# A change to a kernel

A Trainium2 kernel in raw Bass. Each change is traced through the code before it is run; then its result is given, and at the end why.

## The inputs

From the reference program:

~~~python
D_MODEL = 1024
BATCH = 1
SEQ = 1024
DEPTH = 1
ATTN_HEADS = 8
ATTN_HEAD_DIM = 64
ATTN_V_DIM = 2 * ATTN_HEAD_DIM
ROPE_THETA = 500000.0
ROPE_DIM = ATTN_HEAD_DIM // 4
Q_BLOCK = 128
GMLP_WIDTH = D_MODEL
GMLP_GROUPS = 8
GMLP_GROUP_DIM = GMLP_WIDTH // GMLP_GROUPS
GMLP_CHUNK = 128
PEER_HEADS = 8
PEER_KEYS = 128
PEER_EXPERTS = PEER_KEYS * PEER_KEYS
PEER_TOPK = 16
PEER_QDIM = 256
PEER_HALF = PEER_QDIM // 2
PEER_TOKEN_BLOCK = 128
NORM_EPS = 1e-6
N_MOD = 6
Q_COLS = ATTN_HEADS * 2 * ATTN_HEAD_DIM
K_COLS = ATTN_HEADS * 2 * ATTN_HEAD_DIM
V_COLS = ATTN_HEADS * ATTN_V_DIM
Z_COLS = 2 * GMLP_WIDTH
GATE_COLS = 2 * D_MODEL
IN_COLS = Q_COLS + K_COLS + V_COLS + Z_COLS + GATE_COLS
SPLITS = [Q_COLS, Q_COLS + K_COLS, Q_COLS + K_COLS + V_COLS, Q_COLS + K_COLS + V_COLS + Z_COLS]
kernel_name = "hybrid_diffattn_gmlp_peer_encoder"
~~~

The reference program's inputs, by name, type and shape:

~~~text
x: float32 [1, 1024, 1024]
c: float32 [1, 1024]
positions: int32 [1, 1024]
w_ada: float32 [1, 1024, 6144]
b_ada: float32 [1, 6144]
g_pre_mix: float32 [1, 1024]
g_post_mix: float32 [1, 1024]
w_in: float32 [1, 1024, 7168]
lambda_q1: float32 [1, 64]
lambda_k1: float32 [1, 64]
lambda_q2: float32 [1, 64]
lambda_k2: float32 [1, 64]
g_subln: float32 [1, 128]
w_attn_branch: float32 [1, 1024, 1024]
gmlp_ln_g: float32 [1, 1024]
gmlp_ln_b: float32 [1, 1024]
w_spatial: float32 [1, 8, 128, 128]
b_spatial: float32 [1, 8, 128]
w_gmlp_branch: float32 [1, 1024, 1024]
w_out: float32 [1, 1024, 1024]
g_pre_ffn: float32 [1, 1024]
g_post_ffn: float32 [1, 1024]
w_peer_q: float32 [1, 1024, 2048]
peer_sub_keys: float32 [1, 8, 2, 128, 128]
peer_u: float32 [1, 16384, 1024]
peer_v: float32 [1, 16384, 1024]
~~~

## The kernel

This version passes the check below. Parts that the changes do not touch are left out, as marked.

~~~python
import math
from contextlib import ExitStack
import numpy as np
import concourse.bass as bass
from concourse import mybir
F32 = mybir.dt.float32
F32R = mybir.dt.float32r
F16 = mybir.dt.float16
I32 = mybir.dt.int32
U32 = mybir.dt.uint32
ALU = mybir.AluOpType
ACT = mybir.ActivationFunctionType
AXX = mybir.AxisListType.X
P = 128
T = 1024
D = 1024
KT = D // P
TB = T // P
HALF = 512
HEADS = 8
MAP_DIM = 64
TOPK = 16
SIDES = 2 * HEADS
KEYS = 128
# ... lines 25 to 32 left out
ND = 4
NG = TB - ND
EARLY_DOTS = 160
EARLY_UPS = 64
Q0, K0, V0, ZU0, ZV0, GA0, GG0 = 0, 8, 16, 24, 32, 40, 48
class Layer:
# ... lines 39 to 58 left out
            self.ident = self.sb(c, "ident", [P, P])
# ... lines 60 to 116 left out
    def conditioning(self, x):
# ... lines 118 to 130 left out
        with ExitStack() as s:
# ... lines 132 to 142 left out
            with nc.Block() as block:
                @block.sync
                def _(sp):
                    sp.dma_start(cb[:], a["c"].to_broadcast([P, D])).then_inc(small, 16)
                    sp.dma_start(self.ident[:], a["ident"]).then_inc(small, 16)
# ... lines 148 to 221 left out
    def mean_square(self, name, src, rstd, sq, total=None, summed_before=False):
        nc, ps = self.nc, self.psum
# ... lines 224 to 233 left out
        with ExitStack() as c:
# ... lines 235 to 238 left out
            with nc.Block() as block:
# ... lines 240 to 251 left out
                def _(dve):
# ... lines 253 to 264 left out
                    else:
                        dve.wait_ge(meaned, 1)
                        dve.tensor_scalar(token[:], ps[:, 0, 0:TB], EPS, None, ALU.add).then_inc(eps_added, 1)
# ... lines 268 to 317 left out
        pe.matmul(out, w_hi, x_hi, start=start, stop=False)
        pe.matmul(out, w_hi, x_lo, start=False, stop=False)
        return pe.matmul(out, w_lo, x_hi, start=False, stop=stop)
    def projection(self, name, wt, first, x_hi, x_lo, tiles, act_out=None, dve_out=None, pe_after=None, dve_after=None, pool_program=None,
# ... lines 322 to 331 left out
        with ExitStack() as c:
            raw = self.sb(c, f"{name}_w_raw", [P, 2, D])
            w_hi = self.sb(c, f"{name}_w_hi_t", [P, 2, KT, P], F32R)
            w_lo = self.sb(c, f"{name}_w_lo_t", [P, 2, KT, P], F32R)
# ... lines 336 to 347 left out
            with nc.Block() as block:
# ... lines 349 to 368 left out
                def _(act):
                    def split(j, s):
                        act.wait_ge(loaded[s], j * 8 + (16 - 8 * s))
                        act.wait_ge(product, j + 1)
                        act.activation(flat(w_hi, s), raw[:, s], ACT.Copy).then_inc(w_hi_done, 1)
                    def empty(j, s, own):
                        for i in range(per_tile):
# ... lines 376 to 380 left out
                            act.dma_start(self.u_rows[bass.ds(n + row_base, 1)].rearrange("o p n -> (o p) n"), r_out[:, slot]).then_inc(r_stored[slot], 16)
# ... lines 382 to 394 left out
                def _(dve):
                    dve.sem_inc(w_split, 2)
                    def split(j, s):
                        dve.wait_ge(w_hi_done, j + 1)
                        dve.tensor_tensor(flat(w_lo, s), raw[:, s], flat(w_hi, s).bitcast(F32), ALU.subtract).then_inc(w_split, 1)
# ... lines 400 to 474 left out
    def attention(self, h_hi, h_lo):
        nc, w = self.nc, self.a["w_in"]
        ps = self.psum
        acc = [ps[:, 2 * s:2 * s + 2].rearrange("p b t -> p (b t)") for s in range(2)]
        turned = ps[:, 4:6].rearrange("p b t -> p (b t)")
        o_acc = ps[:, 6]
        job = ps[:, 7]
        KK, QQ, VV = range(3)
# ... lines 483 to 504 left out
        stored = [self.sem(f"att_stored{i}") for i in range(2)]
        with ExitStack() as c:
            raw = self.sb(c, "att_raw", [P, D])
            w_hi = self.sb(c, "att_w_hi_t", [P, 2, KT, P], F32R)
            w_lo = self.sb(c, "att_w_lo_t", [P, 2, KT, P], F32R)
# ... lines 510 to 547 left out
            SPLITS = {0: (QQ, 0), 2: (VV, 0), 4: (KK, 1)}
            with nc.Block() as block:
# ... lines 550 to 559 left out
                def _(act):
                    def split_weights(g, i):
# ... lines 562 to 564 left out
                        act.activation(flat(w_hi, r), raw[:], ACT.Copy).then_inc(w_hi_done, 1)
# ... lines 566 to 596 left out
                    def out(h, half):
                        act.wait_ge(out_summed, h.at(2, half + 2))
                        act.wait_ge(stored[1 - half], h.at(16, 16 + 16 * half))
                        act.activation(o[:], o_acc, ACT.Copy).then_inc(out_copied, 1)
                        act.wait_ge(out_copied, h.at(2, half + 2))
                        act.dma_start(self.o_scr[bass.ds(h.at(1, 0), 1), :, cols(half)].rearrange("o p n -> (o p) n"),
                                      o[:]).then_inc(stored[half], 16)
# ... lines 604 to 639 left out
                def _(dve):
# ... lines 641 to 644 left out
                    def split_weights(g, i):
                        r = g.ring(i)
                        dve.wait_ge(w_hi_done, g.at(3, i + 1))
                        dve.tensor_tensor(flat(w_lo, r), raw[:], flat(w_hi, r).bitcast(F32), ALU.subtract).then_inc(w_split, 1)
# ... lines 649 to 732 left out
                def _(pe):
# ... lines 734 to 738 left out
                    for half in range(2):
                        pe.sem_inc(stored[half], 16)
# ... lines 741 to 810 left out
                def _(pool):
                    for half in range(2):
                        pool.wait_ge(stored[half], 16 * (HEADS + 1))
    def gmlp_and_gates(self, h_hi, h_lo):
        nc, a, ps = self.nc, self.a, self.psum
# ... lines 816 to 820 left out
        stored = [self.sem(f"front_stored{i}") for i in range(2)]
# ... lines 822 to 826 left out
        with ExitStack() as c:
# ... lines 828 to 831 left out
            with ExitStack() as p:
# ... lines 833 to 836 left out
                def to_scratch(func, dst, begin, made_before):
                    def act_out(act, j, s, acc, emptied):
                        own = j - begin
                        act.wait_ge(stored[s], (own + made_before) * 8 + (16 - 8 * s))
                        act.activation(buf[:, s], acc, func).then_inc(emptied, 1)
                        act.wait_ge(emptied, j + 3)
                        act.dma_start(dst[bass.ds(own, 1)].rearrange("o p t -> (o p) t"), buf[:, s]).then_inc(stored[s], 16)
# ... lines 844 to 850 left out
                def gates_dve_out(dve, j, s, acc, emptied):
# ... lines 852 to 854 left out
                    dve.tensor_tensor(products[:, s], ada[:, s], cb[:].unsqueeze(1).to_broadcast([P, 2, D]), ALU.mult).then_inc(multiplied, 1)
# ... lines 856 to 863 left out
                with nc.Block() as block:
                    @block.sync
                    def _(sp):
                        sp.dma_start(cb[:], a["c"].to_broadcast([P, D])).then_inc(c_loaded, 16)
# ... lines 868 to 874 left out
                    def _(pe):
                        for s in range(2):
                            pe.sem_inc(stored[s], 16)
# ... lines 878 to 886 left out
                with nc.Block() as block:
                    @block.sync
                    def _(sp):
                        for s in range(2):
                            sp.wait_ge(stored[s], 16 * ((KT + GATES) // 2 + 1))
# ... lines 892 to 917 left out
    def spatial(self, zv, rstd, w, bias, tables):
        nc, a, ps = self.nc, self.a, self.psum
        G = KT
        turned = [ps[:, 2 * s:2 * s + 2].rearrange("p b t -> p (b t)") for s in range(2)]
# ... lines 922 to 933 left out
        stored = [self.sem(f"spatial_stored{s}") for s in range(2)]
# ... lines 935 to 937 left out
        with ExitStack() as c:
            w_hi = self.sb(c, "sp_w_hi", [P, G, P], F32R)
            w_lo = self.sb(c, "sp_w_lo", [P, G, P], F32R)
# ... lines 941 to 945 left out
            with nc.Block() as block:
                @block.sync
                def _(sp):
                    with sp.Fori(0, G // 2) as it:
# ... lines 950 to 955 left out
                        for s in range(2):
                            sp.wait_ge(gated, ready[s])
                            sp.dma_start(self.sg_scr[bass.ds(at[s], 1)].rearrange("o p t -> (o p) t"), sg[:, s]).then_inc(stored[s], 16)
                    for s in range(2):
                        sp.wait_ge(stored[s], 16 * (G // 2 + 1))
# ... lines 961 to 968 left out
                def _(act):
                    act.wait_ge(tables, 32)
                    act.activation(w_hi[:], w[:], ACT.Copy).then_inc(w_hi_done, 1)
# ... lines 972 to 974 left out
                    def high(j, s):
                        act.wait_ge(v_turned, j + 1)
                        act.wait_ge(mixed, j + 1)
                        act.activation(v_hi[:, s], turned[s], ACT.Copy).then_inc(v_hi_done, 1)
# ... lines 979 to 987 left out
                def _(dve):
# ... lines 989 to 991 left out
                    dve.tensor_tensor(w_lo[:], w[:], w_hi[:].bitcast(F32), ALU.subtract).then_inc(w_split, 1)
                    def norm(j, s):
                        dve.tensor_tensor(v[:, s], zv[:, bass.ds(j, 1)].rearrange("p o t -> p (o t)"), rstd[:], ALU.mult).then_inc(normed, 1)
                    def low(j, s):
                        dve.wait_ge(v_hi_done, j + 1)
                        dve.tensor_tensor(v_lo[:, s], turned[s], v_hi[:, s].bitcast(F32), ALU.subtract).then_inc(v_split, 1)
                    def finish(j, s):
                        dve.wait_ge(mixed, j + 3)
                        dve.wait_ge(stored[s], arrivals(j, s))
                        dve.tensor_tensor(sg[:, s].rearrange("h (c p) -> h c p", p=P), sv[s].rearrange("h (c p) -> h c p", p=P),
                                          bias[:, bass.ds(j, 1)].to_broadcast([P, TB, P]), ALU.add).then_inc(biased, 1)
# ... lines 1003 to 1015 left out
                def _(pe):
                    pe.sem_inc(mixed, 2)
                    for s in range(2):
                        pe.sem_inc(stored[s], 16)
# ... lines 1020 to 1025 left out
                    def mix(j, s):
                        pe.wait_ge(v_split, j + 1)
                        pe.wait_ge(biased, j + 1)
                        for k in range(TB):
                            cols = slice(k * P, (k + 1) * P)
                            wh = w_hi[:, bass.ds(j, 1)].rearrange("q o p -> q (o p)")
                            wl = w_lo[:, bass.ds(j, 1)].rearrange("q o p -> q (o p)")
# ... lines 1033 to 1052 left out
    def head_norm(self, o, hi, lo):
        nc, ps = self.nc, self.psum
# ... lines 1055 to 1065 left out
        with ExitStack() as c:
            sq = self.sb(c, "head_sq", [P, 2, T])
            token = self.sb(c, "head_token", [P, HEADS * TB])
            with nc.Block() as block:
# ... lines 1070 to 1086 left out
                def _(pe):
                    for h in range(HEADS):
                        pe.wait_ge(squared, h + 1)
                        self.square_means(pe, ps[:, 4], sq[:, h % 2], self.ones_head, h * TB).then_inc(meaned, 1)
# ... lines 1091 to 1096 left out
                def _(dve):
                    def diagonals(h):
                        if h >= 2:
                            dve.wait_ge(spread, h - 1)
                        self.to_diagonals(dve, sq[:, h % 2], token[:, h * TB:(h + 1) * TB]).then_inc(on_diag, 1)
                    dve.wait_ge(meaned, HEADS)
                    dve.tensor_scalar(token[:], ps[:, 4, 0:HEADS * TB], EPS, None, ALU.add).then_inc(eps_added, 1)
# ... lines 1104 to 1194 left out
    def add_normed(self, name, y, coef, base_dram, x1, dst_dram, total=None, squares_too=False):
        nc, ps = self.nc, self.psum
# ... lines 1197 to 1199 left out
        stored = self.sem(f"{name}_stored")
        squared = self.sem(f"{name}_x1_squared")
        meaned = self.sem(f"{name}_x1_meaned")
        with ExitStack() as c:
# ... lines 1204 to 1210 left out
            with nc.Block() as block:
                @block.sync
                def _(sp):
                    for k in range(KT):
                        sp.wait_ge(added, k + 1)
                        sp.dma_start(dst_dram[:, k], x1[:, k]).then_inc(stored, 16)
                    sp.wait_ge(stored, 16 * KT)
# ... lines 1218 to 1228 left out
                if squares_too:
# ... lines 1230 to 1237 left out
                    def _(pe):
                        for k in range(KT):
                            pe.wait_ge(squared, k + 1)
                            self.square_means(pe, ps[:, 0], sq[:, k % 2], self.ones_mean, k * TB).then_inc(meaned, 1)
# ... lines 1242 to 1246 left out
    def route(self, h2_hi, h2_lo, lists):
        with ExitStack() as c:
            vals = self.sb(c, "top_vals", [P, TB, SIDES, TOPK])
            idxs = self.sb(c, "top_idxs", [P, TB, SIDES, TOPK], F16)
# ... lines 1251 to 1256 left out
    def token_rows(self, h2_hi, h2_lo):
        nc, ps = self.nc, self.psum
        turned = self.sem("rows_turned")
        copied = self.sem("rows_copied")
        stored = [self.sem(f"rows_stored{s}") for s in range(2)]
        with ExitStack() as c:
            rows = self.sb(c, "h2_rows", [P, 2, D])
            to = [ps[:, 2 * s:2 * s + 2].rearrange("p b t -> p (b t)") for s in range(2)]
            with nc.Block() as block:
                @block.tensor
                def _(pe):
                    for g in range(NG):
                        if g >= 2:
                            pe.wait_ge(copied, g - 1)
                        tok = slice((ND + g) * P, (ND + g + 1) * P)
                        for k in range(KT):
                            at = to[g % 2][:, k * P:(k + 1) * P]
                            pe.matmul(at, h2_hi[:, k, tok].bitcast(F32), self.ident[:], start=True, stop=False)
                            last = pe.matmul(at, h2_lo[:, k, tok].bitcast(F32), self.ident[:], start=False, stop=True)
                        last.then_inc(turned, 1)
                @block.scalar
                def _(act):
                    for g in range(NG):
                        act.wait_ge(turned, g + 1)
                        if g >= 2:
                            act.wait_ge(stored[g % 2], 16 * (g // 2))
                        act.activation(rows[:, g % 2], to[g % 2], ACT.Copy).then_inc(copied, 1)
                        act.wait_ge(copied, g + 1)
                        act.dma_start(self.h2_scr[g], rows[:, g % 2]).then_inc(stored[g % 2], 16)
                    for s in range(2):
                        act.wait_ge(stored[s], 16 * (NG // 2))
    def side_tops(self, h2_hi, h2_lo, vals, idxs):
        nc, a, ps = self.nc, self.a, self.psum
# ... lines 1290 to 1297 left out
        NTOPS = 5 * TB + 2
        with ExitStack() as c:
# ... lines 1300 to 1316 left out
            work = self.sb(c, "rq_work", [P, TB, KEYS])
            top_v = self.sb(c, "rq_top_v", [P, TB, TOPK])
            top_i = self.sb(c, "rq_top_i", [P, TB, TOPK], U32)
# ... lines 1320 to 1326 left out
            def top(dve, j, s):
# ... lines 1328 to 1336 left out
                for b in range(TB):
                    done(dve.max(top_v[:, b, 0:8], score[s][:, b]))
                all_so_far()
                for b in range(TB):
                    done(dve.match_replace(work[:, b], top_v[:, b, 0:8], score[s][:, b], LOWEST))
                for b in range(TB):
                    done(dve.max_index(top_i[:, b, 0:8], top_v[:, b, 0:8], score[s][:, b]))
                all_so_far()
                for b in range(TB):
                    done(dve.max(top_v[:, b, 8:16], work[:, b]))
                all_so_far()
                for b in range(TB):
# ... lines 1349 to 1353 left out
            def pe_after(pe, j, s, emptied):
# ... lines 1355 to 1358 left out
                for b in range(TB):
# ... lines 1360 to 1371 left out
    def up_and_lists(self, vals, idxs, h2_hi, h2_lo, expert_at, expert_of, weight_of, dots):
        nc, a, ps = self.nc, self.a, self.psum
        SEL = HEADS * TOPK
        GROUP, QUAD = 8, 4
        PIECES = 8
        GROUPS = P // GROUP
        QUADS = P // QUAD
        PER_BLOCK = 8
# ... lines 1380 to 1382 left out
        LATE = ND * PER_BLOCK
# ... lines 1384 to 1386 left out
        chosen = self.sem("sc_chosen")
        turned = self.sem("sc_turned")
        listed = self.sem("sc_listed")
# ... lines 1390 to 1392 left out
        matrices = self.sem("sc_matrices")
        staged = self.sem("sc_staged")
        stored = self.sem("sc_stored")
        iotas = self.sem("sc_iotas")
        u_loaded = [self.sem(f"sc_u_loaded{s}") for s in range(2)]
        u_hi_done = self.sem("sc_u_hi")
        u_split = self.sem("sc_u_split")
        hidden = self.sem("sc_hidden")
        gelu_done = self.sem("sc_gelu")
        h_stored = [self.sem(f"sc_h_stored{s}") for s in range(2)]
# ... lines 1403 to 1410 stand in the diff
        dotted = self.sem("sc_dotted")
        SPLITS = 4
        u_hi = [h2_hi[:, 2 * r:2 * r + 2, HALF:T] for r in range(SPLITS)]
        u_lo = [h2_lo[:, 2 * r:2 * r + 2, HALF:T] for r in range(SPLITS)]
        with ExitStack() as c:
            cand = self.sb(c, "sc_cand", [P, HEADS, TOPK, TOPK])
            cand2 = self.sb(c, "sc_cand2", [P, HEADS, TOPK * TOPK])
# ... lines 1418 to 1422 left out
            picks = self.sb(c, "sc_picks", [P, 3, SEL])
# ... lines 1424 to 1429 left out
            second = self.sb(c, "sc_second", [SEL, 2, GROUP, KEYS], F16)
            away = self.sb(c, "sc_away", [SEL, 2, GROUP, KEYS], F16)
            w_hi = self.sb(c, "sc_w_hi", [SEL, 2, GROUP, KEYS], F16)
            w_lo = self.sb(c, "sc_w_lo", [SEL, 2, GROUP, KEYS], F16)
            stage = self.sb(c, "sc_stage", [P, KEYS, P])
# ... lines 1435 to 1443 stand in the diff
                    dst = self.route_scr.rearrange("i j (b t) -> b j i t", t=P)
                    def load(j):
                        if j >= C:
                            return
# ... lines 1448 to 1450 left out
                    def store(b, piece):
                        k = slice(piece * KEYS // PIECES, (piece + 1) * KEYS // PIECES)
                        sp.dma_start(dst[b, :, k], stage[:, k]).then_inc(stored, 16)
                    FIRST = 2 + SPLITS
                    for j in range(FIRST):
                        load(j)
                    for b in range(ND + 1):
                        if b == ND:
                            sp.wait_ge(onehots, ND * GROUPS)
                            sp.dma_start(rows[0], self.h2_scr[0]).then_inc(rows_loaded[0], 16)
                        if b:
                            sp.wait_ge(staged, QUADS * b)
# ... lines 1463 to 1471 stand in the diff
                    sp.wait_ge(stored, 16 * PIECES * ND)
                    for s in range(2):
                        sp.wait_ge(h_stored[s], 16 * (C // 2))
                @block.gpsimd
                def _(pool):
                    pool.iota(iota16[:], [[1, TOPK]], base=0, channel_multiplier=0, allow_small_or_imprecise_dtypes=True).then_inc(iotas, 1)
                    pool.iota(key_of[:], [[1, KEYS]], base=0, channel_multiplier=0, allow_small_or_imprecise_dtypes=True).then_inc(iotas, 1)
                    every_u = self.u_rows.rearrange("i j d -> (i j) d")
                    def fetch_u(n):
                        r = n % U_RING
                        if n >= U_RING:
# ... lines 1483 to 1492 stand in the diff
                    n = [0]
                    def do(ins):
                        n[0] += 1
                        ins.then_inc(chain, 1)
                    def all_so_far():
# ... lines 1498 to 1504 stand in the diff
                        idx = idxs[:, b].rearrange("p (h s) k -> p h s k", s=2)
                        cflat = [cand[:, h].rearrange("p a b -> p (a b)") for h in range(HEADS)]
                        weight = picks[:, 2].rearrange("p (h k) -> p h k", k=TOPK)
                        half = lambda w: w.bitcast(F16)[:, 0:SEL * TOPK]
                        eq_flat = half(cand2[:].rearrange("p h c -> p (h c)"))
                        prod_flat = half(cand[:].rearrange("p h k a -> p (h k a)"))
# ... lines 1511 to 1517 left out
                        def picked(side):
                            do(dve.tensor_tensor(prod4, eq4, idx[:, :, side].unsqueeze(2).to_broadcast(shape), ALU.mult))
                            all_so_far()
                            do(dve.tensor_reduce(picks[:, side], prod, AXX, ALU.add))
                        all_so_far()
                        if part == 0:
                            do(dve.tensor_tensor(cand[:], val[:, :, 0].unsqueeze(3).to_broadcast(shape), val[:, :, 1].unsqueeze(2).to_broadcast(shape), ALU.add))
# ... lines 1525 to 1527 left out
                        elif part == 1:
                            for h in range(HEADS):
                                do(dve.match_replace(cand2[:, h], best[:, h, 0:8], cflat[h], LOWEST))
                        elif part == 2:
                            for h in range(HEADS):
                                do(dve.max_index(pos[:, h, 0:8], best[:, h, 0:8], cflat[h]))
                        elif part == 3:
                            for h in range(HEADS):
                                do(dve.max(best[:, h, 8:16], cand2[:, h]))
                            all_so_far()
                            if n:
                                dve.wait_ge(turned, n)
                            dve.tensor_tensor(weight, best[:], best[:, :, 0:1].to_broadcast([P, HEADS, TOPK]), ALU.subtract).then_inc(exp_in, 1)
                        elif part == 4:
                            for h in range(HEADS):
                                do(dve.max_index(pos[:, h, 8:16], best[:, h, 8:16], cand2[:, h]))
                        elif part == 5:
# ... lines 1545 to 1551 left out
                        elif part == 6:
                            picked(0)
                        elif part == 7:
                            matches(1)
                        elif part == 8:
                            picked(1)
                        elif part == 9:
# ... lines 1559 to 1565 left out
                            if g < 0:
                                made.then_inc(chosen, 1)
                                return
                            do(made)
                            dve.scalar_tensor_tensor(picks[:, 0], picks[:, 0], float(KEYS), picks[:, 1], ALU.mult, ALU.add).then_inc(chosen, 1)
                        elif part == 10:
                            dve.wait_ge(chosen, n + 1)
                            do(dve.tensor_copy(expert_at[:, g], picks[:, 0]))
                        elif part == LIST_AT:
# ... lines 1575 to 1581 stand in the diff
                        do(dve.tensor_copy(weight_h[:], scaled[:]))
                        all_so_far()
                        do(dve.tensor_copy(parts[:, 0], weight_h[:]))
                        do(dve.tensor_tensor(parts[:, 1], scaled[:], weight_h[:], ALU.subtract))
                        all_so_far()
                        dve.wait_ge(keys_ready, b + 1)
                        for q in range(GROUPS):
                            s = q % 2
                            if b or q >= 2:
                                dve.wait_ge(onehots, b * GROUPS + q - 1)
                                dve.wait_ge(matrices, b * QUADS + 2 * q - 2)
                            for i in range(GROUP):
                                t = q * GROUP + i
                                at_first = key_pair[:, 0, t:t + 1]
                                dve.tensor_scalar(w_hi[:, s, i], key_of[:], at_first, parts[:, 0, t:t + 1], ALU.is_equal, ALU.mult)
                                dve.tensor_scalar(w_lo[:, s, i], key_of[:], at_first, parts[:, 1, t:t + 1], ALU.is_equal, ALU.mult)
# ... lines 1598 to 1604 stand in the diff
                                split_low(b * PER_BLOCK + SPLITS + AHEAD)
                        dve.wait_ge(onehots, (b + 1) * GROUPS)
                    def dot(n):
                        r, g = n % U_RING, n // P
                        if n % P == 0:
                            dve.wait_ge(rows_loaded[g], 16)
                        dve.wait_ge(u_got[r], 16 * (n // U_RING + 1))
                        dve.tensor_tensor_reduce(out=u_rows[r], in0=u_rows[r], in1=rows[g], scale=1.0, scalar=0.0,
                                                 op0=ALU.mult, op1=ALU.add, accum_out=dots[:, g, n % P:n % P + 1]).then_inc(dotted, 1)
                    def split_low(j):
                        if j >= C:
                            return
                        dve.wait_ge(u_hi_done, j + 1)
                        dve.tensor_tensor(u_lo[j % SPLITS], u_raw[:, j % 2].rearrange("p (h n) -> p h n", h=2), u_hi[j % SPLITS].bitcast(F32),
                                          ALU.subtract).then_inc(u_split, 1)
                    dve.wait_ge(iotas, 2)
                    for j in range(SPLITS):
# ... lines 1622 to 1639 stand in the diff
                    def split(j):
                        s = j % 2
                        act.wait_ge(u_loaded[s], 16 * (j // 2 + 1))
                        act.activation(u_hi[j % SPLITS], u_raw[:, s].rearrange("p (h n) -> p h n", h=2), ACT.Copy).then_inc(u_hi_done, 1)
                    def chunk(j):
# ... lines 1645 to 1651 left out
                        if j + SPLITS < C:
                            split(j + SPLITS)
                    for j in range(SPLITS):
                        split(j)
                    weight = picks[:, 2]
                    def exponentials(n):
                        act.wait_ge(exp_in, n + 1)
                        act.activation(weight, weight, ACT.Exp).then_inc(exp_out, 1)
# ... lines 1660 to 1663 left out
                        for i in range(GROUP):
                            t = q * GROUP + i
                            last = act.activation(away[:, s, i], key_of[:], ACT.Abs, bias=key_pair[:, 1, t:t + 1], scale=-1.0)
                        last.then_inc(distances, 1)
                    for b in range(ND):
# ... lines 1669 to 1675 stand in the diff
                        apart(b, 0)
                        apart(b, 1)
                        if b:
                            act.wait_ge(stored, 16 * PIECES * b)
                        made = AHEAD
                        for q in range(GROUPS):
                            for quad in (2 * q, 2 * q + 1):
                                act.wait_ge(matrices, b * QUADS + quad + 1)
                                act.activation(stage[:, :, quad * QUAD:(quad + 1) * QUAD].rearrange("j i t -> j t i"),
# ... lines 1685 to 1698 stand in the diff
                        s, r = j % 2, j % SPLITS
                        if k == 0:
                            pe.wait_ge(u_split, j + 1)
                            if j >= 2:
                                pe.wait_ge(gelu_done, j - 1)
                        part, cols = k // 4, slice((k % 4) * P, (k % 4 + 1) * P)
                        last = self.product3(pe, hid[s], u_hi[r][:, part, cols], u_lo[r][:, part, cols], h2_hi[:, k, 0:HALF], h2_lo[:, k, 0:HALF],
# ... lines 1706 to 1716 stand in the diff
                            last = pe.transpose(ps[:, 4, i * P:(i + 1) * P], picks[:, i], self.ident[:])
                        last.then_inc(turned, 1)
                        for q in range(GROUPS):
                            for unit in range(UNITS * q, UNITS * (q + 1)):
                                piece(b * PER_BLOCK + AHEAD + unit // KT, unit % KT)
                            pe.wait_ge(onehots, b * GROUPS + q + 1)
                            s = q % 2
                            for half in range(2):
# ... lines 1725 to 1727 left out
                                if b or quad >= 4:
                                    pe.wait_ge(staged, b * QUADS + quad - 3)
                                for t in range(QUAD):
                                    to = ps[:, 4 + quad % 4, t * KEYS:(t + 1) * KEYS]
                                    tok = half * QUAD + t
# ... lines 1733 to 1746 stand in the diff
        SEG = C // NG
        SPAN = SEG // 4
        DOTS = P // SEG
        DOT_CHUNKS = (NG * P - EARLY_DOTS) // DOTS
        DOT_PAIRS = DOT_CHUNKS // 2
        FUSED = C - EARLY_UPS
        LANES = 4
        U_RING, V_RING = 4, 2
# ... lines 1755 to 1781 left out
        u_got = [self.sem(f"ex_u_got{i}") for i in range(U_RING)]
# ... lines 1783 to 1803 left out
        with ExitStack() as c:
            v_hi = self.sb(c, "v_hi", [P, 4, D], F32R)
            v_lo = self.sb(c, "v_lo", [P, 4, D], F32R)
            g = self.sb(c, "g", [P, 2, HALF])
            h = self.sb(c, "h", [P, 2, HALF])
            u_rows = self.sb(c, "ex_u_rows", [P, U_RING, D])
            v_rows = self.sb(c, "ex_v_rows", [P, V_RING * LANES, D])
# ... lines 1811 to 1813 left out
            row = self.sb(c, "ex_row", [P, D])
            u_next = self.sb(c, "ex_u_next", [P, D])
# ... lines 1816 to 1828 left out
            with nc.Block() as block:
                @block.sync
                def _(sp):
# ... lines 1832 to 1844 left out
                    sp.wait_ge(dotted, NG * P - EARLY_DOTS)
                    sp.wait_ge(y_stored, 16 * (NG - 1))
                    for b in range(NG - 1):
                        sp.dma_start(y[:, :, HALF + b * P:HALF + (b + 1) * P], self.y_scr[b]).then_inc(y_back, 16)
                    sp.wait_ge(y_back, 16 * (NG - 1))
                @block.gpsimd
                def _(pool):
                    every_v = a["peer_v"].rearrange("i j d -> (i j) d")
                    every_u = self.u_rows.rearrange("i j d -> (i j) d")
                    def fetch_u(n):
                        r, i = n % U_RING, n - EARLY_DOTS
                        if i >= U_RING:
                            pool.wait_ge(dotted, i - U_RING + 1)
                        if n % P == U_RING - 1 and n // P > 1:
                            pool.dma_start(rows, self.h2_scr[n // P].rearrange("p (h n) -> p h n", h=2)).then_inc(next_rows_loaded, 16)
                        pool.indirect_dma_start(u_rows[:, r], None, every_u,
# ... lines 1861 to 1867 left out
                    for i in range(DOTS):
                        fetch_u(EARLY_DOTS + i)
                    for j in range(C):
                        for i in range(DOTS):
                            if j + 1 < DOT_CHUNKS:
                                fetch_u(EARLY_DOTS + (j + 1) * DOTS + i)
                            fetch_v(j, i)
                @block.scalar
                def _(act):
# ... lines 1877 to 1907 left out
                    def place_row(b, half):
                        act.wait_ge(row_turned, 2 * b + half + 1)
                        if b < NG - 1:
# ... lines 1911 to 1917 left out
                    def gates_curve(b):
                        if b:
                            act.wait_ge(dotted, P * (b + 1) - EARLY_DOTS)
                        act.activation(curve[:], dots[:, b % 2], ACT.Gelu_apprx_tanh).then_inc(curved, 1)
                    def space(b, part):
                        if b or part:
                            act.wait_ge(mixed, 32 * b + SPAN * part)
                        to = spread[:, on:on + 32 * LANES * SPAN].rearrange("p (l m w) -> p l m w", l=LANES, w=32)[:, :, :, 0:1].rearrange("p l m w -> p l (m w)")
                        act.activation(to, gates_t[:].rearrange("p (l m) -> p l m", l=LANES)[:, :, part * SPAN:(part + 1) * SPAN], ACT.Copy).then_inc(spaced, 1)
# ... lines 1927 to 1957 left out
                    row_out(NG - 1)
                    place_row(NG - 1, 0)
                    place_row(NG - 1, 1)
                @block.vector
                def _(dve):
                    dve.memset(spread[:], 0.0).then_inc(zeroed, 1)
                    def dot(n):
                        r, b, i = n % U_RING, n // P, n - EARLY_DOTS
                        if i == 0:
                            dve.wait_ge(rows_loaded, 16)
                        elif n % P == 0:
                            dve.wait_ge(next_rows_loaded, 16 * (b - 1))
                        dve.wait_ge(u_got[r], 16 * (i // U_RING + 1))
                        dve.tensor_tensor_reduce(out=halves(u_rows[:, r]), in0=halves(u_rows[:, r]), in1=rows, scale=1.0, scalar=0.0,
                                                 op0=ALU.mult, op1=ALU.add, accum_out=dots[:, b % 2, n % P:n % P + 1]).then_inc(dotted, 1)
# ... lines 1973 to 1980 left out
                    def split_low(i):
                        if i >= FUSED:
                            return
                        dve.wait_ge(u_hi_done, i + 1)
                        dve.tensor_tensor(u_lo[i % 2], u_raw[i % 2], u_hi[i % 2].bitcast(F32), ALU.subtract).then_inc(u_split, 1)
                    for i in range(2):
                        split_low(i)
                    for j in range(C):
# ... lines 1989 to 2000 left out
                        next_dots = range(EARLY_DOTS + j * DOTS, EARLY_DOTS + (j + 1) * DOTS) if j < DOT_CHUNKS else range(0)
# ... lines 2002 to 2005 left out
                        for n in next_dots[0:1]:
                            dot(n)
# ... lines 2008 to 2013 left out
                        for n in next_dots[1:2]:
                            dot(n)
                        if j in up_of:
                            split_low(up_of[j] + 2)
                        if j >= 2:
                            add(j // 2 - 1, tiles[2:3])
                        for n in next_dots[2:3]:
                            dot(n)
                        if j >= 2:
                            add(j // 2 - 1, tiles[3:4])
                        for n in next_dots[3:4]:
                            dot(n)
                    add(C // 2 - 1, range(KT))
                @block.tensor
                def _(pe):
                    def turn_gates(b):
# ... lines 2030 to 2032 left out
                        pe.transpose(gate_ps, curve[:], self.ident[:]).then_inc(gates_turned, 1)
                    def turn_row(b, half):
                        pe.wait_ge(row_copied, b + 1)
                        pe.wait_ge(gates_held, min(b + 2, NG))
                        if half:
                            pe.wait_ge(row_placed, 2 * b + 1)
                        for k in range(4):
                            at = (4 * half + k) * P
                            last = pe.transpose(turn_ps[:, k * P:(k + 1) * P], row[:, at:at + P], self.ident[:])
                        last.then_inc(row_turned, 1)
                    def up(j):
# ... lines 2044 to 2049 left out
                        for k in range(KT):
                            part, cols = k // 4, slice((k % 4) * P, (k % 4 + 1) * P)
                            last = self.product3(pe, hid, u_hi[i % 2][:, part, cols], u_lo[i % 2][:, part, cols], h2_hi[:, k, 0:HALF], h2_lo[:, k, 0:HALF],
# ... lines 2053 to 2094 left out
                    turn_row(NG - 1, 0)
                    turn_row(NG - 1, 1)
# ... lines 2097 to 2145 left out
~~~

## The check

Each version is built for the chip and then run in the instruction-level simulator with its race detector on. The run must end, and the outputs must be finite and agree with the reference within bounds. A version can fail by a data race, a semaphore race, a deadlock, NaN or inf, wrong values, a read of memory that it has not written, or a refusal by the build. The simulator fills memory that was never written with NaN and refuses most reads of bytes that still belong to an earlier tile.

## Change 1, to the kernel above

~~~diff
--- before.py
+++ after.py
@@ -1403,8 +1403,11 @@
         hid = [ps[:, s] for s in range(2)]
         U_RING = 6
         TAIL = C - LATE
-        PER_CHUNK = EARLY_DOTS // TAIL
         LOW_AFTER = (3, 4, 6, 7, 9)
+        ORDER = (0, ND, 1, ND + 1, 2, 3, ND + 2, ND + 3)
+        TURN_OF = [ORDER.index(b) for b in range(TB)]
+        BETWEEN = 2
+        STEPS = {g: 2 + 13 * (g - BETWEEN) for g in range(BETWEEN, NG)}
         EXP_AT, CHOSEN_AT, TURN_AT, LIST_AT = 4, 9, 11, 14
         rows_loaded = [self.sem(f"sc_rows_loaded{s}") for s in range(2)]
         u_got = [self.sem(f"sc_u_got{r}") for r in range(U_RING)]
@@ -1435,9 +1438,8 @@
             u_raw = self.sb(c, "sc_u_raw", [P, 2, D])
             gelu = self.sb(c, "sc_gelu_t", [P, 2, HALF])
             rows = [w[:].rearrange("k s g n -> k (s g n)").bitcast(F32) for w in (away, second)]
-            flat_cand = (cand[:].rearrange("p h a b -> p (h a b)"), cand2[:].rearrange("p h c -> p (h c)"))
-            u_rows = [flat_cand[r // 2][:, r % 2 * D:(r % 2 + 1) * D] for r in range(4)]
-            u_rows += [w[:].rearrange("k s g n -> k (s g n)").bitcast(F32) for w in (w_hi, w_lo)]
+            u_rows = [w[:].rearrange("k s g n -> k (s g n)").bitcast(F32) for w in (w_hi, w_lo)]
+            u_rows += [stage[:, i * KT:(i + 1) * KT].rearrange("p k t -> p (k t)") for i in range(U_RING - 2)]
             with nc.Block() as block:
                 @block.sync
                 def _(sp):
@@ -1463,9 +1465,12 @@
                         if b == ND:
                             sp.dma_start(rows[1], self.h2_scr[1]).then_inc(rows_loaded[1], 16)
                         for i in range(PER_BLOCK):
-                            if b and i < PIECES // 2:
+                            if 0 < b < ND and i < PIECES // 2:
                                 store(b - 1, 2 * i)
                                 store(b - 1, 2 * i + 1)
+                            elif b == ND and i == 0:
+                                for piece in range(PIECES):
+                                    store(b - 1, piece)
                             load(b * PER_BLOCK + FIRST + i)
                     for j in range((ND + 1) * PER_BLOCK + FIRST, C):
                         load(j)
@@ -1483,10 +1488,11 @@
                             pool.wait_ge(dotted, n - U_RING + 1)
                         pool.indirect_dma_start(u_rows[r], None, every_u,
                                                 bass.IndirectOffsetOnAxis(ap=expert_at[:, n // P, n % P:n % P + 1], axis=0)).then_inc(u_got[r], 16)
-                    pool.wait_ge(listed, NG)
+                    pool.wait_ge(listed, BETWEEN)
+                    pool.wait_ge(matrices, ND * QUADS)
                     for n in range(EARLY_DOTS):
-                        if n == 4:
-                            pool.wait_ge(matrices, ND * QUADS)
+                        if n == 2:
+                            pool.wait_ge(stored, 16 * PIECES * ND)
                         fetch_u(n)
                 @block.vector
                 def _(dve):
@@ -1498,7 +1504,7 @@
                         if n[0]:
                             dve.wait_ge(chain, n[0])
                     def routing(n, part):
-                        b = n // 2 if n % 2 == 0 else ND + n // 2
+                        b = ORDER[n]
                         g = b - ND
                         shape = [P, HEADS, TOPK, TOPK]
                         val = vals[:, b].rearrange("p (h s) k -> p h s k", s=2)
@@ -1575,7 +1581,7 @@
                             dve.wait_ge(turned, n + 1)
                             dve.tensor_copy(expert_of[:, g], ps[:, 2 + g % 2, 0:P]).then_inc(listed, 1)
                     def tables(b):
-                        dve.wait_ge(turned, 2 * b + 1)
+                        dve.wait_ge(turned, TURN_OF[b] + 1)
                         dve.tensor_copy(key_pair[:].rearrange("k a t -> k (a t)"), ps[:, 4, 0:2 * P]).then_inc(keys_ready, 1)
                         do(dve.tensor_scalar(scaled[:], ps[:, 4, 2 * P:3 * P], WEIGHT_SCALE, None, ALU.mult))
                         all_so_far()
@@ -1598,7 +1604,8 @@
                             dve.wait_ge(distances, b * GROUPS + q + 1)
                             dve.tensor_scalar(second[:, s].rearrange("k g n -> k (g n)"), away[:, s].rearrange("k g n -> k (g n)"),
                                               0.0, None, ALU.is_equal).then_inc(onehots, 1)
-                            routing(2 * b + 1, q)
+                            if b < BETWEEN:
+                                routing(TURN_OF[ND + b], q)
                             if q == 1:
                                 split_low(b * PER_BLOCK + SPLITS + AHEAD - 1)
                             if q == GROUPS // 2 + 1:
@@ -1622,18 +1629,21 @@
                         split_low(j)
                     for b in range(ND):
                         for part in range(CHOSEN_AT + 1):
-                            routing(2 * b, part)
+                            routing(TURN_OF[b], part)
                             if part == 1 and b:
                                 split_low(b * PER_BLOCK + 3)
                             if part in LOW_AFTER:
                                 split_low(b * PER_BLOCK + SPLITS + LOW_AFTER.index(part))
                         tables(b)
+                    split_low(LATE + 3)
+                    for step in range(TAIL):
+                        split_low(LATE + SPLITS + step)
+                        for i in range(EARLY_DOTS * max(step - 1, 0) // (TAIL - 1), EARLY_DOTS * step // (TAIL - 1)):
+                            dot(i)
+                        for g in range(BETWEEN, NG):
+                            if 0 <= step - STEPS[g] <= LIST_AT:
+                                routing(TURN_OF[ND + g], step - STEPS[g])
                     dve.wait_ge(listed, NG)
-                    split_low(LATE + 3)
-                    for n in range(EARLY_DOTS):
-                        if n % PER_CHUNK == 0:
-                            split_low(LATE + SPLITS + n // PER_CHUNK)
-                        dot(n)
                     dve.wait_ge(dotted, EARLY_DOTS)
                 @block.scalar
                 def _(act):
@@ -1669,7 +1679,7 @@
                         j = b * PER_BLOCK
                         chunk(j)
                         chunk(j + 1)
-                        exponentials(2 * b)
+                        exponentials(TURN_OF[b])
                         for i in range(2, AHEAD):
                             chunk(j + i)
                         act.wait_ge(keys_ready, b + 1)
@@ -1685,14 +1695,17 @@
                                                ps[:, 4 + quad % 4].rearrange("j (t i) -> j t i", i=KEYS), ACT.Copy).then_inc(staged, 1)
                             if q + 2 < GROUPS:
                                 apart(b, q + 2)
-                            if q == EXP_AT:
-                                exponentials(2 * b + 1)
+                            if q == EXP_AT and b < BETWEEN:
+                                exponentials(TURN_OF[ND + b])
                             if UNITS * (q + 1) >= KT * (made + 1 - AHEAD):
                                 chunk(j + made)
                                 made += 1
                         assert made == PER_BLOCK
                     for j in range(LATE, C):
                         chunk(j)
+                        for g in range(BETWEEN, NG):
+                            if j - LATE == STEPS[g] + EXP_AT:
+                                exponentials(TURN_OF[ND + g])
                 @block.tensor
                 def _(pe):
                     def piece(j, k):
@@ -1706,11 +1719,16 @@
                                              k == 0, k == KT - 1)
                         if k == KT - 1:
                             last.then_inc(hidden, 1)
+                    def turn_list(g):
+                        pe.wait_ge(chosen, TURN_OF[ND + g] + 1)
+                        if g >= 2:
+                            pe.wait_ge(listed, g - 1)
+                        pe.transpose(ps[:, 2 + g % 2, 0:P], picks[:, 0], self.ident[:]).then_inc(turned, 1)
                     for b in range(ND):
                         for i in range(AHEAD):
                             for k in range(KT):
                                 piece(b * PER_BLOCK + i, k)
-                        pe.wait_ge(chosen, 2 * b + 1)
+                        pe.wait_ge(chosen, TURN_OF[b] + 1)
                         if b:
                             pe.wait_ge(staged, b * QUADS)
                         for i in range(3):
@@ -1733,14 +1751,14 @@
                                     pe.matmul(to, second[:, s, tok], w_hi[:, s, tok], start=True, stop=False)
                                     last = pe.matmul(to, second[:, s, tok], w_lo[:, s, tok], start=False, stop=True)
                                 last.then_inc(matrices, 1)
-                            if q == TURN_AT:
-                                pe.wait_ge(chosen, 2 * b + 2)
-                                if b >= 2:
-                                    pe.wait_ge(listed, b - 1)
-                                pe.transpose(ps[:, 2 + b % 2, 0:P], picks[:, 0], self.ident[:]).then_inc(turned, 1)
+                            if q == TURN_AT and b < BETWEEN:
+                                turn_list(b)
                     for j in range(LATE, C):
                         for k in range(KT):
                             piece(j, k)
+                        for g in range(BETWEEN, NG):
+                            if j - LATE == STEPS[g] + TURN_AT:
+                                turn_list(g)
     def experts(self, h2_hi, h2_lo, y, expert_at, expert_of, weight_of, dots):
         nc, a, ps = self.nc, self.a, self.psum
         C = KEYS
~~~

### Trace

1. The diff by hunk.
   - Constants: PER_CHUNK is removed; ORDER, TURN_OF, BETWEEN=2 and STEPS are added.
   - `u_rows` moves from cand/cand2/w_hi/w_lo to w_hi, w_lo and four pieces of `stage`.
   - SP: the last block's eight stores all issue at i == 0.
   - Pool: waits `listed` 2, `matrices`, and `stored` before n == 2.
   - DVE: the routing index goes through ORDER. Token blocks 6 and 7 are routed in the tail, between dots.
   - ACT: `exponentials` is renumbered, two of them in the tail.
   - PE: `turn_list(g)`, with two in the tail, using PSUM banks 2 and 3.

2. Numbers. TB=8, ND=4, NG=4, LATE=32. C is set on an unprinted line. FUSED = C - EARLY_UPS with 128 later, and the old `n // PER_CHUNK` over 160 dots, both fit C=64, so TAIL=32. ORDER=(0,4,1,5,2,3,6,7). TURN_OF for blocks 0..7 is 0,2,4,5,1,3,6,7. STEPS={2:2, 3:15}. Routing of g=2 spans steps 2..16 and g=3 spans 15..29, both inside 0..31.

3. Do the counted semaphores advance in turn order on every engine?
   - DVE issues routing 0; 1 inside tables(0); 2; 3 inside tables(1); 4; 5; then 6 and 7 in the tail.
   - PE raises `turned` for block 0, list 0, block 1, list 1, block 2, block 3, list 2, list 3, giving 1..8.
   - ACT issues exponentials 0,1,2,3,4,5,6,7.
   - `tables(3)` waits `turned` >= 6, and PE's transposes for block 3 make exactly 6. All three engines agree.

4. Can `picks` be overwritten while PE reads it? Part 3 of turn n waits `turned` >= n before writing the weight third, and the index thirds are written later in parts 6 and 8. For turn 5, which now directly follows turn 4, `turned` 5 comes after block 2's three transposes. For turn 7 the wait is 7, after `turn_list(2)`. That wait covers each case. For g<0, `made` increments only `chosen`, outside the chain, but `tables(b)` waits `turned`, which follows `chosen`, before the next routing.

5. Overlap of turns 6 and 7. Step 15 runs part 13 of turn 6 and part 0 of turn 7; step 16 runs part 14 of turn 6 (`wait_ge(turned, 7)`, then the copy from bank 2) and part 1 of turn 7. Part 0 rewrites cand, whose printed uses for turn 6 ended by part 9 at step 11. Every part begins with `all_so_far()`. Lines 1511-1517, 1525-1527 and 1559-1565 are left out and not judged.

6. PSUM banks. `turn_list(2)` writes bank 2 after `listed` >= 1, which is list 0's copy out; `turn_list(3)` writes bank 3 after `listed` >= 2. `hid` uses banks 0 and 1, and the matrices use 4..7. The Trainium skill's PSUM page forbids two engines in one bank and quadrant at once; here the waits on `turned` and `listed` separate PE and DVE in both banks.

7. New row buffers. w_hi is [SEL,2,8,128] fp16, or 1024 fp32 words, so it holds one row. `stage[:, i*8:(i+1)*8]` is 8*128=1024 words for i=0..3, giving r=2..5 on keys 0..31. There are six slots, matching U_RING, and no allocation grows.
   - Slots 0 and 1: pool waits `matrices` >= 128, the last matmul reading w_hi/w_lo. The DVE writes precede it through `onehots`.
   - Slots 2..5: `if n == 2` waits `stored` >= 16*8*4=512. SP issues the last eight stores only after `staged` 128, so ACT's writes and the store reads are both finished. 512 is the full total, so no partial count can satisfy it.
   - From n=6, `wait_ge(dotted, n - 5)` frees each slot.

8. Are all stores still issued? b=1..3 store blocks 0..2 in pairs for i<4, and b=4 stores block 3 once: 32 DMAs, 512. ACT's `stored` waits of 128, 256 and 384 still match blocks already issued.

9. Does pool read expert rows before they exist? Dots 0..159 use n//128 of 0 or 1. Part 10 writes `expert_at[:, g]` with a chain increment, later parts wait for the chain, and part 14 increments `listed`. Thus `listed` >= 2 covers g=0 and 1. Tail writes touch g=2 and 3 only, a disjoint region.

10. Row operands. rows[0] (away) is loaded after `onehots` 64, rows[1] (second) after `staged` 128. Tail routing uses cand/cand2, no longer row slots. That separation is what permits dots and routing to interleave.

11. Dots per step: step 0 gives none, step 1 gives 0..4, step 2 gives 5..9, step 31 gives 154..159. The ranges abut and total 160. The former loop rebound `n`, which would break the chain counter `n[0]` used by tail routing; the new loop uses `i`, so `n` remains a list.

12. Deadlock at the tail's start? Splits stay consecutive: block 3 reaches 34 (taking AHEAD=6 from the spacing of the calls; it is not printed), then `split_low(LATE + 3)`=35, then 36+step. The first dots, at step 1, need pool, which needs SP's stores, which need `staged` 128. ACT and PE reach that in block 3 using chunks up to 31. SP's load(37) precedes the stores; its slot wait is on a left-out line, but freeing the slot would need at most split 35, issued before any dot. No cycle.

13. Deadlock over turn 6? Part 3 at step 5 follows split_low(41), needing ACT's split in chunk 37. ACT waits in exponentials(6) after chunk 38, beyond that. Part 9 at step 11 follows split_low(47), supplied by chunk 43, after the exponential. PE waits `chosen` 7 after piece 45; step 11 needs hidden only through chunk 43. Step 16 needs `turned` 7 and split_low(52) from chunk 48; PE is past `turn_list(2)` by then.

14. Deadlock over turn 7? Part 3 at step 18 follows split 54 from chunk 50; ACT waits after chunk 51. Part 9 at step 24 follows split 60 from chunk 56; PE waits after piece 58. Part 14 at step 29 needs `turned` 8, and splits above 63 return. Every supplier lies ahead of the waiter.

15. Removed neighbours: tables(2) and tables(3) lose routing's chain waits inside the q loop. Reuse of w_hi/w_lo still carries `wait_ge(onehots, ...)` and `wait_ge(matrices, ...)`, and `all_so_far()` follows the writes of `parts` before the loop. `key_pair` is rewritten only after the `onehots` wait ending tables. These waits hold without the removed ones.

16. Weighing. No step yields a fault. The riskiest access is the gather into `stage`, closed by `pool.wait_ge(stored, 16 * PIECES * ND)`; next is the tail's three-engine handshake, whose step distances leave slack. The remaining risk lies in left-out routing lines. The forecast is that the version passes.

Verdict before the run: it passes the check (chance of passing: 87 in 100).

### Result

The version passed the check. It also gave the right result on a Trainium2 chip.

## Why change 1 passed

A near version deadlocked:

~~~text
DeadlockException: Deadlock detected!
simulate(): machine quiescent with 18 timeline(s) still parked — deadlock:
  core 0 I-11299: parked on SemWait { wait: SyncWait { sync_type: semaphore, id: 125, ant_name: Some("sc_u_got2"), wait_mode: sem_ge_imm, wait_value: Some(16), wait_reg: None }, receive_overhead_ns: 7 }
  core 0 I-12947: parked on SemWait { wait: SyncWait { sync_type: semaphore, id: 114, ant_name: Some("sc_u_loaded1"), wait_mode: sem_ge_imm, wait_value: Some(320), wait_reg: None }, receive_overhead_ns: 8 }
[cut]
~~~

From that version to this one:

~~~diff
--- before.py
+++ after.py
@@ -1404,5 +1404,4 @@
         U_RING = 6
         TAIL = C - LATE
-        PER_CHUNK = EARLY_DOTS // TAIL
         LOW_AFTER = (3, 4, 6, 7, 9)
         ORDER = (0, ND, 1, ND + 1, 2, 3, ND + 2, ND + 3)
@@ -1467,7 +1466,10 @@
                             sp.dma_start(rows[1], self.h2_scr[1]).then_inc(rows_loaded[1], 16)
                         for i in range(PER_BLOCK):
-                            if b and i < PIECES // 2:
+                            if 0 < b < ND and i < PIECES // 2:
                                 store(b - 1, 2 * i)
                                 store(b - 1, 2 * i + 1)
+                            elif b == ND and i == 0:
+                                for piece in range(PIECES):
+                                    store(b - 1, piece)
                             load(b * PER_BLOCK + FIRST + i)
                     for j in range((ND + 1) * PER_BLOCK + FIRST, C):
@@ -1637,5 +1639,5 @@
                     for step in range(TAIL):
                         split_low(LATE + SPLITS + step)
-                        for i in range(step * PER_CHUNK, (step + 1) * PER_CHUNK):
+                        for i in range(EARLY_DOTS * max(step - 1, 0) // (TAIL - 1), EARLY_DOTS * step // (TAIL - 1)):
                             dot(i)
                         for g in range(BETWEEN, NG):
~~~

The weak spot is a loop through SP, Pool and DVE. The first gather into `stage` memory (slot 2) cannot start early: at `n == 2` Pool waits `pool.wait_ge(stored, 16 * PIECES * ND)`, 512, so all eight stores of block 3 must be issued and landed.

In the near version those stores were placed in pairs, one pair before each of `load(38)`, `load(39)`, `load(40)` and `load(41)`. DVE had five dots placed straight after `split_low(36)`. Dot 2 waits for `sc_u_got2` >= 16, the first line of the message. ACT waits for `sc_u_loaded1` >= 320, which is 16 * 20, so `split(39)` lacks `load(39)`. That load reuses the raw slot of 37 (its wait is on a left-out line, so this link is likely). `split_low(37)` stood behind the blocked dots. The last two pairs of stores stood behind `load(39)`.

The line that prevents this is `elif b == ND and i == 0:`, which issues all eight stores before `load(38)`. They need only `staged` 128 and loads up to 37, the last of which needs at most split 35. The new dot range also leaves step 0 without dots. Alone it would likely not suffice: dots at step 1 follow `split_low(37)`, yet the last pair would stand behind `load(40)`, which needs split 38 (not run). The rule, that an in-order queue must not hold a supplier behind its own consumer, comes from the code and the message.

The trace in hindsight. The forecast was right. Step 12 decided it: "SP's load(37) precedes the stores", and freeing that slot needs at most split 35, issued before any dot. Recounted against the code, step 12 holds. Step 8 only counted the stores; their place before `load(38)` mattered more than their total of 32. Step 12 rested on the left-out slot wait of `load` and on AHEAD=6, step 2 on an inferred C=64, and step 5 left unprinted routing lines unjudged. The pass settles, for the simulator, the doubts about those lines; the chip run gave the right result too.

To carry over. When a wait for all stores gates gathers whose consumers also free the load ring, check on the issuing queue that every store stands before the first load whose slot is freed only behind those consumers.
